# A change to a kernel

A Trainium2 kernel in raw Bass. Each change is traced through the code before it is run; then its result is given, and at the end why.

## The inputs

From the reference program:

~~~python
D_MODEL = 1024
BATCH = 1
SEQ = 1024
DEPTH = 2
N_META = 16
HEAD_DIM = 64
RWKV_HEADS = 8
RWKV_WIDTH = RWKV_HEADS * HEAD_DIM
DECAY_LORA = 64
ICLR_LORA = 64
GATE_LORA = 160
GN_EPS = 64e-5
MLA_HEADS = 8
QK_NOPE_DIM = 64
QK_ROPE_DIM = 32
V_HEAD_DIM = 64
Q_LORA_RANK = 256
KV_LORA_RANK = 256
ROPE_THETA = 10000.0
ATTN_BLOCK = 128
MLA_WIDTH = MLA_HEADS * V_HEAD_DIM
D_FF = 2816
CONV_WIDTH = 3
N_BRANCHES = 2
RWKV_COLS = 3 * RWKV_WIDTH + DECAY_LORA + ICLR_LORA + GATE_LORA
MLA_COLS = Q_LORA_RANK + KV_LORA_RANK + QK_ROPE_DIM
GATE_COLS = N_BRANCHES * D_MODEL
IN_COLS = RWKV_COLS + MLA_COLS + GATE_COLS
DEEPNORM_ALPHA = float((2 * DEPTH) ** 0.25)
DEEPNORM_BETA = float((8 * DEPTH) ** -0.25)
LN_EPS = 1e-5
RMS_EPS = 1e-6
kernel_name = "hybrid_rwkv7_mla_convffn_deepnorm"
~~~

The reference program's inputs, by name, type and shape:

~~~text
x: float32 [1, 1024, 1024]
meta_tokens: float32 [16, 1024]
ln_in_g: float32 [1024]
ln_in_b: float32 [1024]
w_in: float32 [2, 1024, 4416]
mu_shift: float32 [2, 1824]
w0: float32 [2, 512]
w_lora_up: float32 [2, 64, 512]
a0: float32 [2, 512]
a_lora_up: float32 [2, 64, 512]
g_lora_up: float32 [2, 160, 512]
k_k: float32 [2, 512]
k_a: float32 [2, 512]
r_k: float32 [2, 8, 64]
lnx_g: float32 [2, 512]
lnx_b: float32 [2, 512]
q_norm_g: float32 [2, 256]
w_uq: float32 [2, 256, 768]
kv_norm_g: float32 [2, 256]
w_uk: float32 [2, 256, 512]
w_uv: float32 [2, 256, 512]
w_proj_rwkv: float32 [2, 512, 1024]
w_proj_mla: float32 [2, 512, 1024]
w_out: float32 [2, 1024, 1024]
ln1_g: float32 [2, 1024]
ln1_b: float32 [2, 1024]
w_up: float32 [2, 1024, 5632]
conv_w: float32 [2, 3, 5632]
conv_b: float32 [2, 5632]
w_down: float32 [2, 2816, 1024]
ln2_g: float32 [2, 1024]
ln2_b: float32 [2, 1024]
~~~

## The kernel

This version passes the check below. Parts that the changes do not touch are left out, as marked.

~~~python
import itertools
import math
from contextlib import ExitStack
import concourse.bass as bass
from concourse import mybir
F32 = mybir.dt.float32
F32R = mybir.dt.float32r
ACT = mybir.ActivationFunctionType
ALU = mybir.AluOpType
AX = mybir.AxisListType
P = 128
DM = 1024
SEQ = 1024
META = 16
T = SEQ + META
DEPTH = 2
KD = DM // P
NB = 3
NW = 348
TP = NB * NW
# ... lines 21 to 40 left out
TD = T // 2
TQ = TD // 2
KF = FT // 2
MF = KD // 2
ORDER = (1, 3, 5, 6, 7, 4, 2)
RING = 14
NU = len(ORDER) * MF
# ... lines 48 to 51 left out
SB = 26
NBL = CH // SB
# ... lines 54 to 57 left out
    def __init__(self, sem, credit=0, step=1):
        self.sem, self.credit, self.step = sem, credit, step
    def of(self, n):
        return n * self.step + self.credit * self.step
    def give(self, eng):
        eng.sem_inc(self.sem, self.credit * self.step)
class Steps:
    def __init__(self, sem, names):
        self.sem, self.names, self.per, self.at = sem, list(names), len(names), 0
        assert len(set(self.names)) == self.per, self.names
    def give(self, eng):
        eng.sem_inc(self.sem, self.per)
    def did(self, ins, name):
        assert self.names[self.at] == name, (self.names[self.at], name)
        self.at = (self.at + 1) % self.per
        ins.then_inc(self.sem, 1)
    def of(self, i, name, back=0):
        value = i * self.per + (1 - back) * self.per + self.names.index(name) + 1
        assert not isinstance(value, int) or value > 0, (i, name, back)
        return value
class Phase:
    FIRST = 180
    LATE = 3
    def __init__(self, nc, *names):
        self.nc, self.names = nc, names
    def __enter__(self):
        self.stack = ExitStack()
        self.sems = [self.stack.enter_context(self.nc.semaphore(n, num=self.FIRST + i)) for i, n in enumerate(self.names)]
# ... lines 86 to 94 left out
def build(nc, a, out):
    ds = bass.ds
    cursor = [0]
    def place(name, shape, dt, at):
        n = 4
        for s in shape[1:]:
            n *= s
        t = nc.alloc_sbuf_tensor_at(name, shape, dt, offset=at)
        cursor[0] = at + (n + 31) // 32 * 32
        return t
    def after(name, shape, dt=F32):
        return place(name, shape, dt, cursor[0])
    cursor[0] = 16512
    h_hi = after("h_hi", [P, KD, TP], F32R)
    low_tiles_at = cursor[0]
    h_lo = after("h_lo", [P, KD, TP], F32R)
    w_at = cursor[0]
    w_raw = [after(f"w_raw{i}", [P, 1024]) for i in range(2)]
    w_hi, w_lo = [], []
# ... lines 114 to 117 left out
    ident = after("ident", [P, P])
    ones = after("ones", [P, P])
# ... lines 120 to 125 left out
    base = cursor[0]
    EPS_LN, EPS_RMS, EPS_GN, LN_SCALE = (consts[:, i:i + 1] for i in range(4))
    psum = nc.alloc_psum_tensor("psum", [P, 8, 512], F32)
    pset = [psum[:, 0:NB, 0:NW], psum[:, NB:2 * NB, 0:NW]]
    def dram(name, shape):
        return nc.dram_tensor(name, shape, F32, kind="Internal").ap()
# ... lines 132 to 145 left out
    V_QN, V_KN, V_L1G, V_L1B, V_L2G, V_L2B, V_CW = 43, 45, 47, 55, 63, 71, 79
    def chunks3(ap):
        return ap.rearrange("p (b n) -> p b n", b=NB)
    def two(ap):
        return ap.rearrange("p (b n) -> p b n", b=2)
    def nrange(n):
        return slice(n * NW, (n + 1) * NW)
    def product(bank, kt, lhs_hi, lhs_lo, rhs_hi, rhs_lo, ready=None):
        last = None
# ... lines 155 to 164 left out
    def two_products(his, los, high_ready, low_ready, sem):
        for k in range(KD):
            high_ready(k)
            for u in range(2):
                for q, half in enumerate((his, los)):
                    for n in range(NB):
                        nc.tensor.matmul(pset[u][:, n, :], wtile(half[u], KD)(k), h_hi[:, k, nrange(n)], start=(k == 0 and q == 0), stop=False)
            low_ready(k)
            for u in range(2):
                for n in range(NB):
                    last = nc.tensor.matmul(pset[u][:, n, :], wtile(his[u], KD)(k), h_lo[:, k, nrange(n)], start=False, stop=(k == KD - 1))
                if k == KD - 1:
                    sem(last, u)
    def keep_warm(bank, n):
        for _ in range(n):
            nc.tensor.matmul(psum[0:CH, bank, 0:4 * CH], ident[0:CH, 0:CH], pair_mask[:, :], start=True, stop=True)
    def product32(bank, pairs):
        last = None
# ... lines 183 to 189 left out
        for view, src in parts:
# ... lines 191 to 204 left out
        loaded0, loaded1, hi_done, split, used = s5
# ... lines 206 to 208 left out
    def wtile(slot, kt, w=P, off=0):
        return lambda k: slot[:, k * w + off:k * w + off + P]
# ... lines 211 to 266 left out
        acts, dves, pools = Steps(act_s, act_names), Steps(dve_s, dve_names), Steps(pool_s, pool_names)
# ... lines 268 to 468 left out
    def landing(name, l, n):
        return landings.enter_context(nc.semaphore(f"{name}{l}", num=Phase.FIRST - 1 - Phase.LATE * l - n))
# ... lines 471 to 473 left out
    def layer(l):
        w_in_v = a["w_in"][l].rearrange("(k p) n -> p k n", p=P)
        vecs = vecs_of[l]
# ... lines 477 to 481 left out
        latent = after("latent", [P, 2 * LT, TP])
        sq = [after(f"lat_sq{i}", [P, TP]) for i in range(2)]
        rs = after("lat_rs", [P, TP])
# ... lines 485 to 494 left out
        tiles = [("qn", 0), ("qn", 1), ("qn", 2), ("qn", 3), ("ra", 0), ("rb", 0), ("ra", 1), ("rb", 1),
                 ("kn", 0), ("kn", 1), ("kn", 2), ("kn", 3)]
# ... lines 497 to 508 left out
        with Phase(nc, "raw0_loaded", "raw1_loaded", "hi_done", "split", "used", "act_steps", "dve_steps", "pe_tile",
# ... lines 510 to 520 left out
            def _(sp):
# ... lines 522 to 561 left out
                for c in range(NC):
# ... lines 563 to 569 left out
                    if 2 <= c < 6:
                        e = c // 2 - 1
                        half, whole = ((qh0[e], q_d[e]), (kh0[e], k_d[e]))[c % 2]
# ... lines 573 to 580 left out
            def _(pool):
                for n in range(2):
                    nc.gpsimd.tensor_tensor(w_hi[n][:, :], w_raw[1 - n][:, :], consts[:, 4:5].broadcast_to([P, 1024]), ALU.mult).then_inc(hi_done, 1)
                    pool.wait_ge(hi_done, n + 1)
                    nc.gpsimd.tensor_tensor(w_lo[n][:, :], w_raw[1 - n][:, :], w_hi[n][:, :], ALU.subtract).then_inc(split, 1)
            @block.tensor
            def _(pe):
                def tile(u, t):
                    if u >= 3:
                        pe.wait_ge(split, u - 2)
                    product(pset[t % 2], KD, wtile(w_hi3[u % 3], KD), wtile(w_lo3[u % 3], KD), hk(h_hi), hk(h_lo)).then_inc(used, 1)
# ... lines 592 to 598 stand in the diff
                squares(3, 0)
                keep_warm(7, 2)
                pe.wait_ge(acts.sem, acts.of(0, "sq2"))
# ... lines 602 to 604 left out
                pe.wait_ge(acts.sem, acts.of(0, "sq3"))
# ... lines 606 to 623 left out
                for c in range(NC):
                    if c >= 2:
                        who = u_acts if c % 2 == 0 else u_dves
# ... lines 627 to 630 left out
                pe.wait_ge(u_acts.sem, u_acts.of(0, f"cp{copied[-1]}"))
                keep_warm(0, 4)
            @block.scalar
            def _(act):
# ... lines 635 to 640 stand in the diff
                    act.wait_ge(pe_tile, n)
                    if n == 2:
                        act.wait_ge(dves.sem, dves.of(0, "n1"))
                    acts.did(nc.scalar.activation(chunks3(rs[:, :]), pset[t % 2], ACT.Ln, bias=EPS_RMS, scale=1.0 / LORA), "ln_" + name)
# ... lines 645 to 942 left out
                def mine(name):
                    dve.wait_ge(dves.sem, dves.of(0, name))
# ... lines 945 to 1141 left out
        PQ = [slice(0, 4), slice(4, 8), slice(8, NC)]
# ... lines 1143 to 1366 left out
                def mine(name):
                    dve.wait_ge(dves.sem, dves.of(0, name))
# ... lines 1369 to 1659 left out
                def mine(name):
                    dve.wait_ge(dves.sem, dves.of(0, name))
# ... lines 1662 to 1738 left out
        TOP = 229344 - 4 * KD * TP
# ... lines 1740 to 1761 left out
        acc = place("acc", [P, KD, TP], F32, mid_at)
        ROW = (4 * (TP + 2) + 31) // 32 * 32
        low_row = [low_at + ROW * i for i in range(3)]
        tot = place("tot", [P, TP], F32, low_row[2])
        lrs = tot
# ... lines 1767 to 1773 left out
        NCONV = 2
        BACK_FIRST, BACK_LAST = (0, 4), (1, 5, 2, 6, 3, 7)
# ... lines 1776 to 1805 left out
        lsq = [place(f"lsq{i}", [P, TP], F32, TOP + ROW * i) for i in range(2)]
# ... lines 1807 to 1826 left out
        ring_d, _ = pieces("ring_d", 2, TOP + KF * PAIR)
        assert TOP + KF * PAIR + 4 * PAIR <= 229344
        ring_e, _ = pieces("ring_e", 1, low_row[1])
# ... lines 1830 to 1835 left out
        def slot_of(u):
# ... lines 1837 to 1843 stand in the diff
        low_tiles = place("low_tiles", [P, KD, TP], F32, low_tiles_at)
        low_view = [low_tiles[:, k, :] for k in range(KD)]
        cursor[0] = lsq_end
        sq_sum, sq_tmp, c_mean, dd, d_last, delta = low_view[0], low_view[1:3], low_view[3], low_view[5], low_view[6], low_view[7]
# ... lines 1848 to 1850 left out
        class ShiftedNorm:
            def __init__(self, sems, more, g_col, b_col, mean_bank, var_bank):
                self.pe = Steps(sems[0], ["C0", "C1", "C2", "mean", "sums", "var"])
                self.act = Steps(sems[1], [f"cc{b}" for b in range(NB)] + [f"sq{k}" for k in range(KD)] + ["dd", "ln", "rs"] + [f"hi{k}" for k in range(KD)] + more)
                dve = []
                for k in sorted(DEVIATED):
                    dve += [f"d{j}" for j in DEVIATED[k]] + [f"q{j}" for j in SUMMED.get(k, ())]
                dve += [f"d{KD - 1}", "delta", "s0", "s1", "v", "s2", "s3", "s4", "n0"]
                for k in range(KD):
                    if k + 1 < KD:
                        dve += ([f"s{k + 1}"] if k + 1 > 4 else []) + [f"n{k + 1}"]
                    dve += [f"lo{k}"]
                self.dve = Steps(sems[2], dve)
                self.g_col, self.b_col = g_col, b_col
                self.mean_bank, self.var_bank = mean_bank, var_bank
# ... lines 1866 to 1896 left out
            act.wait_ge(n.dve.sem, n.dve.of(0, "delta"))
# ... lines 1898 to 1900 left out
            act.wait_ge(n.act.sem, n.act.of(0, "ln"))
# ... lines 1902 to 1914 left out
        def shifted_dve(dve, n):
            stt = nc.vector.scalar_tensor_tensor
            def corrected(k):
                n.dve.did(nc.vector.tensor_tensor(acc[:, k, :], d_last[:, :] if k == KD - 1 else acc[:, k, :], delta[:, :], ALU.subtract), f"s{k}")
            def scaled(k):
                dve.wait_ge(n.dve.sem, n.dve.of(0, f"s{k}"))
                n.dve.did(stt(acc[:, k, :], acc[:, k, :], vecs[:, n.g_col + k:n.g_col + k + 1], lrs[:, :], ALU.mult, ALU.mult), f"n{k}")
            n.dve.did(nc.vector.tensor_tensor(d_last[:, :], acc[:, KD - 1, :], c_mean[:, :], ALU.subtract), f"d{KD - 1}")
            dve.wait_ge(n.pe.sem, n.pe.of(0, "mean"))
            n.dve.did(stt(chunks3(delta[:, :]), n.mean_bank, 1.0 / DM, chunks3(c_mean[:, :]), ALU.mult, ALU.subtract), "delta")
            dve.wait_ge(n.dve.sem, n.dve.of(0, "delta"))
            corrected(0)
            corrected(1)
            dve.wait_ge(n.act.sem, n.act.of(0, "dd"))
            dve.wait_ge(n.pe.sem, n.pe.of(0, "var"))
# ... lines 1930 to 1932 left out
            dve.wait_ge(n.act.sem, n.act.of(0, "rs"))
            scaled(0)
            for k in range(KD):
                if k + 1 < KD:
                    if k + 1 > 4:
                        corrected(k + 1)
# ... lines 1939 to 2048 stand in the diff
        pe_n = [f"{x_}{p}" for p in CONV for x_ in "gv"] + [f"{n}_{p}" for p in FAST for n in (PRODUCTS if p < LAST else LAST_ORDER)]
# ... lines 2050 to 2062 left out
        down_units = [(x, i, j) for x, i in enumerate(ORDER) for j in range(MF)]
# ... lines 2064 to 2069 left out
        def done_name(i, j):
            return f"x{i}_{KF - 1}" if j == MF - 1 else f"d{i}_{j}"
# ... lines 2072 to 2078 stand in the diff
                   "g_pe", "g_act", "g_dve", "g_all_in", "y_rest_in", "gate0_in", "gate1_in", "x_in", "x_rounded", "m0_steps", "m1_steps", "m_rounded", "next_up", "first_sum", "turned", "stored",
# ... lines 2080 to 2083 left out
            outs = Steps(sm[5], ["r0", "p0", "t0", "r1", "p1", "t1"])
            n1 = ShiftedNorm(sm[6:9], [f"acc{k}" for k in BACK_FIRST + BACK_LAST], V_L1G, V_L1B, pset[1], pset[0])
            loaded, hi_done, split = (Count(sm[9], 0, 16), Count(sm[10], 0, 16)), Count(sm[11]), Count(sm[12], 2)
# ... lines 2087 to 2093 stand in the diff
            f_out, early_split = sm[45:47], sm[47]
            slot_in, slot_hi, slot_lo = sm[48:51], Steps(sm[51], [f"w{u}" for u in range(NU)]), Steps(sm[52], [f"w{u}" for u in range(NU)])
            p_hi, p_sum, p_lo = Steps(sm[53], piece_n), Steps(sm[54], sum_n), Steps(sm[55], piece_n)
# ... lines 2097 to 2102 left out
            ga = Steps(sm[30], ["sq0", "sq1", "ln0", "sq2", "ln1", "sq3", "ln2", "ln3"]
                       + [f"rs{j}" for j in range(RT)] + [f"hi{j}" for j in range(RT)])
            gd = Steps(sm[31], [f"c{j}" for j in range(RT)] + ["n0", "b0", "g0"]
                       + [f"{n}{j + (n != 'lo')}" for j in range(RT - 1) for n in ("n", "b", "g", "lo")] + [f"lo{RT - 1}"])
            g_all_in, y_rest_in, gate_in, x_in, x_rounded = sm[32], sm[33], sm[34:36], sm[36], sm[37]
            m0s, m1s = Steps(sm[38], ["x", "z0", "z1"]), Steps(sm[39], ["m0", "z0", "lo0", "m1", "z1", "lo1"])
            m_rounded, next_up, first_sum, turned, stored = sm[40:45]
# ... lines 2110 to 2138 left out
            def _(sp):
# ... lines 2140 to 2262 left out
                if l + 1 < DEPTH:
                    sp.wait_ge(pdn.sem, pdn.of(0, done_name(2, 1)))
                    for s in range(2):
                        sp.dma_start(kview(KD)(w_raw[s]), first_unit(l + 1, s)).then_inc(next_in[s], 16)
                    for s in range(2):
                        sp.wait_ge(next_lo, s + 1)
                        sp.dma_start(kview(KD)(w_raw[s]), first_unit(l + 1, 2 + s)).then_inc(next_in[s], 16)
                    sp.wait_ge(next_lo, 3)
                    for dst, src in mixed_unit(l + 1):
                        sp.dma_start(dst, src).then_inc(next_in[0], 16)
# ... lines 2273 to 2283 stand in the diff
                m_used.give(pool)
# ... lines 2285 to 2324 left out
            def _(pe):
# ... lines 2326 to 2356 left out
                def fast_products(p):
                    first = p == NCONV
# ... lines 2359 to 2368 left out
                def down_product(u, tiles=range(KF)):
# ... lines 2370 to 2372 left out
                    if tiles[0] == 0:
                        pe.wait_ge(slot_lo.sem, slot_lo.of(0, f"w{u}"))
                        if u < 4:
                            if u == 1:
                                pe.wait_ge(evd.sem, evd.of(0, f"U2_{LAST}"))
# ... lines 2378 to 2384 stand in the diff
                        hi, lo, _ = ring_slot(x, k)
# ... lines 2386 to 2399 left out
                def mean(j):
# ... lines 2401 to 2477 left out
                    fast_products(p)
# ... lines 2479 to 2497 stand in the diff
                ga.give(act)
# ... lines 2499 to 2545 left out
                def taken(p, x_):
                    bank = pset["gv".index(x_)]
                    act.wait_ge(pes.sem, pes.of(0, f"{x_}{p}"))
                    acts.did(nc.scalar.activation(row(p, "u" + x_)[:, 2:TP + 2].rearrange("p (b n) -> p b n", b=NB), bank, ACT.Copy), f"r{x_}{p}")
                    if (p, x_) == (1, "g"):
                        region_free(act)
                    tap(p, x_, bank, lambda t: chunks3(t[:, :]))
# ... lines 2553 to 2659 left out
                slot_high(2)
# ... lines 2661 to 2666 stand in the diff
                            for k in range(3):
                                piece_high(x + 1, k)
                        if j == 3:
                            for k in range(3, KF):
# ... lines 2671 to 2684 stand in the diff
                dves.give(dve)
                ddn.give(dve)
                p_sum.give(dve)
                p_lo.give(dve)
                stt = nc.vector.scalar_tensor_tensor
# ... lines 2690 to 2697 left out
                for j in range(RT):
                    t = gt[j % 2]
                    def mine(name):
                        dve.wait_ge(gd.sem, gd.of(0, name))
# ... lines 2702 to 2848 left out
                def piece_sum(i, k):
                    src = {5: yq, 6: zq, 7: zq, 4: zq}[i]
                    dst = yq if i == 7 else xq
# ... lines 2852 to 2860 left out
                def down_taken(u):
                    x, i, j = down_units[u]
                    dve.wait_ge(pdn.sem, pdn.of(0, done_name(i, j)))
                    if x:
                        dve.wait_ge(ddn.sem, ddn.of(0, taken_name(ORDER[x - 1], j)))
                    else:
                        dve.wait_ge(n1.act.sem, n1.act.of(0, f"acc{j + MF}"))
                    b = down_bank(u)
# ... lines 2869 to 2878 stand in the diff
                conv(0, "g")
                for n in (2, 4):
                    for k in range(MF):
# ... lines 2882 to 2924 left out
                for u, (x, i, j) in enumerate(down_units):
                    if u:
                        down_taken(u - 1)
                    if x + 1 < len(ORDER):
# ... lines 2929 to 2934 left out
                                piece_low(x + 1, k)
# ... lines 2936 to 2952 stand in the diff
    landings.close()
def _shape_constants():
    import numpy as np
    f = np.float32
    half = ROPE // 2
# ... lines 2958 to 2996 left out
~~~

## The check

Each version is built for the chip and then run in the instruction-level simulator with its race detector on. The run must end, and the outputs must be finite and agree with the reference within bounds. A version can fail by a data race, a semaphore race, a deadlock, NaN or inf, wrong values, a read of memory that it has not written, or a refusal by the build. The simulator fills memory that was never written with NaN and refuses most reads of bytes that still belong to an earlier tile. The race detector takes semaphore waits and drains, with what follows from them, as order. Queue order serves between TensorE's matmuls and transposes, except in the row-tile case below; on another engine it does not order a compute instruction's write after an earlier compute instruction's read, whatever the distance. It also counts as data races, when nothing orders them, two engines on one PSUM bank and 32-partition quadrant, reads included; two matmuls from different row tiles of one tiling mode into one bank and quadrant; and two Pool instructions in which different Q7 cores both read or both write the same 16 partitions, the cores being counted from each operand's start partition. A wait on an engine's compute instruction covers its earlier compute instructions. Most reads of SBUF or PSUM bytes last written under another tensor's name are refused, padding included.

## Change 1, to the kernel above

~~~diff
--- before.py
+++ after.py
@@ -592,7 +592,8 @@
                 def squares(t, n):
                     product32(pset[t % 2], [(ones[:, :], sq[i][:, :]) for i in range(2)]).then_inc(pe_tile, 1)
                 pe.sem_inc(used, 2)
-                keep_warm(7, 2)
+                if l == 0:
+                    keep_warm(7, 2)
                 pe.wait_ge(acts.sem, acts.of(0, "sq0"))
                 tile(2, 2)
                 pe.wait_ge(acts.sem, acts.of(0, "sq1"))
@@ -635,6 +636,13 @@
                 acts.give(act)
                 def latent_tile(n, u, t, slot):
                     act.wait_ge(used, u + 1)
+                    if l and u < 2:
+                        for dst, kind, name in ((latent[:, n, :], ACT.Copy, "cp"), (sq[slot][:, :], ACT.Square, "sq")):
+                            for c in range(2):
+                                at, q = c * TD, (TD // 2, (TP - TD) // 2)[c]
+                                last = nc.scalar.activation(dst[:, at:at + 2 * q].rearrange("p (b n) -> p b n", b=2), psum[:, (4, 0)[u] + 2 * c:(4, 0)[u] + 2 * c + 2, 0:q], kind)
+                            acts.did(last, f"{name}{n}")
+                        return
                     acts.did(nc.scalar.activation(chunks3(latent[:, n, :]), pset[t % 2], ACT.Copy), f"cp{n}")
                     acts.did(nc.scalar.activation(chunks3(sq[slot][:, :]), pset[t % 2], ACT.Square), f"sq{n}")
                 def rms(t, n, name, bias):
@@ -1837,7 +1845,7 @@
             return slot_d if u == 2 else slots[u % 3]
         def ring_slot(x, k):
             return ring[(x * KF + k) % RING]
-        ot = [[place(f"ot{h}{i}", [P, 512], F32, base + 2048 * (8 * h + i)) for i in range(SEQ // P)] for h in range(2)]
+        ot = [[place(f"ot{h}{i}", [P, 512], F32, 2048 * (4 * h + i % 4) + (base if i < 4 else 16512)) for i in range(SEQ // P)] for h in range(2)]
         cursor[0] = lsq_end
         assert cursor[0] <= 229344, cursor[0]
         assert KD == 8
@@ -1939,110 +1947,346 @@
                     scaled(k + 1)
                 dve.wait_ge(n.act.sem, n.act.of(0, f"hi{k}"))
                 n.dve.did(stt(h_lo[:, k, :], acc[:, k, :], vecs[:, n.b_col + k:n.b_col + k + 1], h_hi[:, k, :], ALU.add, ALU.subtract), f"lo{k}")
-        class Norm:
-            def __init__(self, sems, before, more, g_col, b_col, mean_bank, var_bank, final=False):
-                self.pe = Steps(sems[0], ["mean"] + [f"v{k}" for k in range(KD)])
-                act_end, dve_end = [f"hi{k}" for k in range(KD)], ["n0"] + [f"{n}{k + (n == 'n')}" for k in range(KD - 1) for n in ("n", "lo")] + [f"lo{KD - 1}"]
+        COLS = (slice(0, TD), slice(TD, TP))
+        QUARTER = (TD // 2, (TP - TD) // 2)
+        half_row = [place(f"half{i}", [P, TP - TD if i < 4 else TD], F32, TOP + (4 * (TP - TD) + 31) // 32 * 32 * i) for i in range(9)]
+        e_tot, e_sqs, e_sqt, r_tot, r_mean, r_last, r_delta, r_dd = half_row[0], half_row[1], half_row[2:4], half_row[4], half_row[5], half_row[6], half_row[7], half_row[8]
+        sqs, sqt = e_sqs[:, 0:TD], [t[:, 0:TD] for t in e_sqt]
+        def quarters(ap):
+            return ap.rearrange("p (b n) -> p b n", b=2)
+        def acc_half(k, c):
+            return acc[:, k, COLS[c]]
+        def bank2(b, c):
+            return psum[:, b:b + 2, 0:QUARTER[c]]
+        def ones_half(bank, c, src, start, stop):
+            n = QUARTER[c]
+            for q in range(2):
+                last = nc.tensor.matmul(psum[:, bank + q, 0:n], ones[:, :], src[:, q * n:(q + 1) * n], start=start, stop=stop)
+            return last
+        class HalfNorm:
+            def __init__(self, sems, g_col, b_col, final):
+                self.pe = Steps(sems[0], ["e_mean", "e_var", "C", "mean", "sums", "var"])
+                act = [f"e_sq{k}" for k in range(KD)] + ["e_ln", "e_rs"] + [f"e_b{k}" for k in range(4)]
+                act += ["cc"] + [f"e_b{k}" for k in range(4, KD)] + ["sq0", "sq1", "sq2", "sq3", "sq4", "sq5"]
+                act += (["e_ev0_5", "e_ev0_7"] if final else []) + ["sq6"] + (["e_ev1_5", "e_ev1_7"] if final else [])
+                act += ["sq7", "dd", "ln", "rs"]
                 if final:
-                    act_end = [f"b{k}" for k in range(5)] + [x for n in range(3) for x in (f"ev0_{2 * n + 1}", f"b{5 + n}")] + ["ev0_7"]
-                    act_end += [f"ev1_{i}" for i in range(1, 8, 2)]
-                    dve_end = [f"n{k}" for k in range(5)] + [x for n in range(3) for x in (f"n{5 + n}", f"ev0_{2 * n}")] + ["ev0_6"]
-                    dve_end += [f"ev1_{i}" for i in range(0, 8, 2)]
-                self.act = Steps(sems[1], [f"sq{k}" for k in range(KD)] + ["ln", "rs"] + act_end + more)
-                self.dve = Steps(sems[2], before + [f"c{k}" for k in range(KD)] + dve_end)
-                self.final = final
-                self.g_col, self.b_col = g_col, b_col
-                self.mean_bank, self.var_bank = mean_bank, var_bank
+                    act += [f"b{k}" for k in range(5)] + ["ev0_1", "b5", "ev0_3", "b6", "b7", "ev1_1", "ev1_3"]
+                else:
+                    act += [f"b{k}" for k in range(KD)]
+                self.act = Steps(sems[1], act)
+                dve = [f"e_t{k}" for k in range(1, KD)] + ["e_c0", "e_c1"]
+                for k in range(2, KD):
+                    dve += [f"e_c{k}", f"e_q{k - 1}"]
+                dve += [f"e_q{KD - 1}", "t1", "t2", "t3"] + [f"e_n{k}" for k in range(4)] + ["t4"] + [f"e_n{k}" for k in range(4, KD)]
+                dve += [f"d{k}" for k in range(5)] + ["q1", "q2", "t5", "d5", "q3", "q4"]
+                dve += (["e_ev0_4", "e_ev0_6"] if final else ["e_lo0", "e_lo1"]) + ["t6", "d6", "q5", "q6"]
+                dve += (["e_ev1_4", "e_ev1_6"] if final else []) + ["d7", "delta"] + ([] if final else ["e_lo2"]) + ["s0", "v"]
+                dve += ["s1", "s2", "s3", "s4"] if final else [f"e_lo{k}" for k in range(3, KD)]
+                if final:
+                    dve += [f"n{k}" for k in range(4)] + ["s5", "n4", "s6", "n5", "ev0_0", "s7", "n6", "ev0_2", "n7", "ev1_0", "ev1_2"]
+                else:
+                    dve += ["n0", "s1", "n1"]
+                    for k in range(KD):
+                        dve += [f"lo{k}"] + ([f"s{k + 2}", f"n{k + 2}"] if k + 2 < KD else [])
+                self.dve = Steps(sems[2], dve)
+                self.g_col, self.b_col, self.final = g_col, b_col, final
         def mean_of_first(n):
             for c in range(NB):
                 nc.tensor.matmul(n.mean_bank[:, c, :], ones[:, :], tot[:, nrange(c)], start=True, stop=False)
-        def out_pe(pe, n, turned):
-            def turn(k, i):
-                return nc.tensor.transpose(psum[:, i, k % 4 * P:(k % 4 + 1) * P], acc[:, k, META + i * P:META + (i + 1) * P], ident[:, :])
-            for k in range(4):
+        def late_pe(pe, n, turned, u):
+            if u == 21:
+                pe.wait_ge(n.dve.sem, n.dve.of(0, f"e_t{KD - 1}"))
+                n.pe.did(ones_half(4, 1, e_tot, True, True), "e_mean")
+            if u == 23:
+                pe.wait_ge(n.dve.sem, n.dve.of(0, f"e_q{KD - 1}"))
+                n.pe.did(ones_half(6, 1, e_sqs, True, True), "e_var")
+            if u == 25:
+                pe.wait_ge(n.dve.sem, n.dve.of(0, "t3"))
+                n.pe.did(ones_half(4, 0, r_tot, True, True), "C")
+            if u in (26, 27) and n.final:
+                h = u - 26
+                for i in range(4, 8):
+                    if h == 0:
+                        pe.wait_ge(n.act.sem, n.act.of(0, "cc"))
+                    else:
+                        pe.wait_ge(n.act.sem, n.act.of(0, f"e_b{KD - 1}"))
+                        who = (n.dve, n.act)[i % 2]
+                        pe.wait_ge(who.sem, who.of(0, f"e_ev0_{i}"))
+                    for k in range(4):
+                        last = turn(4 * h + k, i, i)
+                    last.then_inc(turned, 1)
+        def turn(k, i, bank):
+            return nc.tensor.transpose(psum[:, bank, k % 4 * P:(k % 4 + 1) * P], acc[:, k, META + i * P:META + (i + 1) * P], ident[:, :])
+        def late_act(act, n, turned, u):
+            def evict(h):
+                for i in (5, 7):
+                    act.wait_ge(turned, 4 * h + i - 3)
+                    if h == 0:
+                        act.wait_ge(p_lo.sem, p_lo.of(0, f"4_{KF - 1}"))
+                    n.act.did(nc.scalar.activation(ot[h][i][:, :], psum[:, i, :], ACT.Copy), f"e_ev{h}_{i}")
+            def normal(k):
+                act.wait_ge(n.dve.sem, n.dve.of(0, f"e_n{k}"))
+                if not n.final and k == 0:
+                    act.wait_ge(p_lo.sem, p_lo.of(0, f"2_{KF - 1}"))
+                dst = acc_half(k, 1) if n.final else h_hi[:, k, COLS[1]]
+                n.act.did(nc.scalar.activation(dst, acc_half(k, 1), ACT.Identity, bias=vecs[:, n.b_col + k:n.b_col + k + 1]), f"e_b{k}")
+            if u == 21:
+                for k in range(KD):
+                    act.wait_ge(n.dve.sem, n.dve.of(0, f"e_c{k}"))
+                    if k >= 3:
+                        act.wait_ge(n.dve.sem, n.dve.of(0, f"e_q{k - 2}"))
+                    n.act.did(nc.scalar.activation((e_sqt[k % 2] if k else e_sqs)[:, :], acc_half(k, 1), ACT.Square), f"e_sq{k}")
+            if u == 23:
+                act.wait_ge(n.pe.sem, n.pe.of(0, "e_var"))
+                n.act.did(nc.scalar.activation(quarters(e_tot[:, :]), bank2(6, 1), ACT.Ln, bias=EPS_LN, scale=1.0 / DM), "e_ln")
+                act.wait_ge(n.act.sem, n.act.of(0, "e_ln"))
+                n.act.did(nc.scalar.activation(e_tot[:, :], e_tot[:, :], ACT.Exp, scale=-0.5), "e_rs")
+            if u == 24:
+                for k in range(4):
+                    normal(k)
+            if u == 25:
+                act.wait_ge(n.pe.sem, n.pe.of(0, "C"))
+                n.act.did(nc.scalar.activation(quarters(r_mean[:, :]), bank2(4, 0), ACT.Copy, scale=1.0 / (4 * P)), "cc")
+                for k in range(4, KD):
+                    normal(k)
+                for k in range(3):
+                    squared(act, n, k)
+            if u == 26:
+                for k in range(3, 6):
+                    squared(act, n, k)
+                if n.final:
+                    evict(0)
+            if u == 27:
+                squared(act, n, 6)
+                if n.final:
+                    evict(1)
+        def squared(act, n, k):
+            act.wait_ge(n.dve.sem, n.dve.of(0, f"d{k}"))
+            if k >= 3:
+                act.wait_ge(n.dve.sem, n.dve.of(0, f"q{k - 2}"))
+            n.act.did(nc.scalar.activation((sqt[k % 2] if k else sqs)[:, :], r_last[:, :] if k == KD - 1 else acc_half(k, 0), ACT.Square), f"sq{k}")
+        def late_dve(dve, n, turned, u):
+            tt, stt = nc.vector.tensor_tensor, nc.vector.scalar_tensor_tensor
+            def mine(name):
+                dve.wait_ge(n.dve.sem, n.dve.of(0, name))
+            def summed_square(name, sq, before):
+                dve.wait_ge(n.act.sem, n.act.of(0, sq))
+                if before is not None:
+                    mine(before)
+                total_, one = (e_sqs, e_sqt) if name[0] == "e" else (sqs, sqt)
+                n.dve.did(tt(total_[:, :], total_[:, :], one[int(name[-1]) % 2][:, :], ALU.add), name)
+            def total(k):
+                if k > 1:
+                    mine(f"t{k - 1}")
+                if k > 3:
+                    dve.wait_ge(ddn.sem, ddn.of(0, taken_name(2, k - 4)))
+                if k == 4:
+                    dve.wait_ge(n.pe.sem, n.pe.of(0, "C"))
+                n.dve.did(tt(r_tot[:, :], acc_half(0, 0) if k == 1 else r_tot[:, :], acc_half(k, 0), ALU.add), f"t{k}")
+            def scaled(k):
+                dve.wait_ge(n.act.sem, n.act.of(0, "e_rs"))
+                n.dve.did(stt(acc_half(k, 1), acc_half(k, 1), vecs[:, n.g_col + k:n.g_col + k + 1], e_tot[:, :], ALU.mult, ALU.mult), f"e_n{k}")
+            def deviated(k):
+                if k == 0:
+                    dve.wait_ge(n.act.sem, n.act.of(0, "cc"))
+                mine(f"t{max(k, 4)}")
+                n.dve.did(tt(acc_half(k, 0), acc_half(k, 0), r_mean[:, :], ALU.subtract), f"d{k}")
+            def evict(h):
+                for i in (4, 6):
+                    dve.wait_ge(turned, 4 * h + i - 3)
+                    if h == 0:
+                        dve.wait_ge(p_lo.sem, p_lo.of(0, f"4_{KF - 1}"))
+                    n.dve.did(nc.vector.tensor_copy(ot[h][i][:, :], psum[:, i, :]), f"e_ev{h}_{i}")
+            if u == 20:
+                dve.wait_ge(p_lo.sem, p_lo.of(0, f"7_{KF - 1}"))
+                dve.wait_ge(ddn.sem, ddn.of(0, taken_name(7, MF - 1)))
+                for k in range(1, KD):
+                    if k > 1:
+                        mine(f"e_t{k - 1}")
+                    n.dve.did(tt(e_tot[:, :], acc_half(0, 1) if k == 1 else e_tot[:, :], acc_half(k, 1), ALU.add), f"e_t{k}")
+            if u == 21:
+                dve.wait_ge(n.pe.sem, n.pe.of(0, "e_mean"))
+                for k in range(KD):
+                    n.dve.did(stt(quarters(acc_half(k, 1)), bank2(4, 1), -1.0 / DM, quarters(acc_half(k, 1)), ALU.mult, ALU.add), f"e_c{k}")
+                    if k >= 2:
+                        summed_square(f"e_q{k - 1}", f"e_sq{k - 1}", f"e_q{k - 2}" if k > 2 else None)
+                summed_square(f"e_q{KD - 1}", f"e_sq{KD - 1}", f"e_q{KD - 2}")
+            if u == 24:
+                dve.wait_ge(ddn.sem, ddn.of(0, taken_name(4, MF - 1)))
+                for k in range(1, 4):
+                    total(k)
+                for k in range(4):
+                    scaled(k)
+            if u == 25:
+                total(4)
+                for k in range(4, KD):
+                    scaled(k)
+                for k in range(5):
+                    deviated(k)
+                summed_square("q1", "sq1", None)
+                summed_square("q2", "sq2", "q1")
+            if u == 26:
+                total(5)
+                deviated(5)
+                summed_square("q3", "sq3", "q2")
+                summed_square("q4", "sq4", "q3")
+                if n.final:
+                    evict(0)
+                else:
+                    for k in range(2):
+                        low_half(dve, n, k, "e_")
+            if u == 27:
+                total(6)
+                deviated(6)
+                summed_square("q5", "sq5", "q4")
+                summed_square("q6", "sq6", "q5")
+                if n.final:
+                    evict(1)
+        def low_half(dve, n, k, e):
+            c = 1 if e else 0
+            dve.wait_ge(n.act.sem, n.act.of(0, f"{e}b{k}"))
+            n.dve.did(nc.vector.scalar_tensor_tensor(h_lo[:, k, COLS[c]], acc_half(k, c), vecs[:, n.b_col + k:n.b_col + k + 1], h_hi[:, k, COLS[c]],
+                                                     ALU.add, ALU.subtract), f"{e}lo{k}")
+        def next_part(s, c, k, w, x, first, last):
+            n = QUARTER[c]
+            for q in range(2):
+                at = c * TD + q * n
+                ins = nc.tensor.matmul(psum[:, (4, 0)[s] + 2 * c + q, 0:n], wtile(w[s], KD)(k), x[:, k, at:at + n], start=first, stop=last)
+            return ins
+        def tail_pe(pe, n, turned, next_lo, next_up):
+            def high_parts(s, ks):
+                for k in ks:
+                    for w in (w_hi, w_lo):
+                        next_part(s, 1, k, w, h_hi, k == 0 and w is w_hi, False)
+            pe.wait_ge(n.dve.sem, n.dve.of(0, "t6"))
+            if n.final:
+                for x_, i in (("dve", 4), ("act", 5)):
+                    who = {"dve": n.dve, "act": n.act}[x_]
+                    pe.wait_ge(who.sem, who.of(0, f"e_ev1_{i}"))
+            ones_half(4, 0, r_tot, True, False)
+            if not n.final:
+                pe.wait_ge(next_lo, 2)
+                pe.wait_ge(n.act.sem, n.act.of(0, f"e_b{KD - 1}"))
+                high_parts(0, range(4))
+            pe.wait_ge(ddn.sem, ddn.of(0, taken_name(2, MF - 1)))
+            n.pe.did(ones_half(4, 0, acc_half(KD - 1, 0), False, True), "mean")
+            pe.wait_ge(n.dve.sem, n.dve.of(0, "q6"))
+            n.pe.did(ones_half(0, 0, sqs, True, False), "sums")
+            if n.final:
+                keep_warm(2, 2)
+            else:
+                high_parts(0, range(4, KD))
+            pe.wait_ge(n.act.sem, n.act.of(0, "sq7"))
+            n.pe.did(ones_half(0, 0, sqt[1], False, True), "var")
+            if n.final:
+                keep_warm(2, 10)
+                pe.wait_ge(n.act.sem, n.act.of(0, "e_ev1_7"))
+                pe.wait_ge(n.dve.sem, n.dve.of(0, "e_ev1_6"))
+                for k in range(KD):
+                    pe.wait_ge(n.act.sem, n.act.of(0, f"b{k}"))
+                    for i in range(4):
+                        last = turn(k, i, ((2, 3, 6, 7), (0, 1, 4, 5))[k // 4][i])
+                        if k % 4 == 3:
+                            last.then_inc(turned, 1)
+                return
+            high_parts(1, range(KD))
+            for k in range(KD):
+                pe.wait_ge(n.dve.sem, n.dve.of(0, f"e_lo{k}"))
+                for s in range(2):
+                    next_part(s, 1, k, w_hi, h_lo, False, k == KD - 1)
+            pe.wait_ge(n.dve.sem, n.dve.of(0, "v"))
+            for k in range(KD):
                 pe.wait_ge(n.act.sem, n.act.of(0, f"b{k}"))
-                for i in range(SEQ // P):
-                    last = turn(k, i)
-                    if k == 3:
-                        last.then_inc(turned, 1)
-            for i in range(SEQ // P):
-                who = (n.dve, n.act)[i % 2]
-                pe.wait_ge(who.sem, who.of(0, f"ev0_{i}"))
-                for k in range(4, KD):
-                    pe.wait_ge(n.act.sem, n.act.of(0, f"b{k}"))
-                    last = turn(k, i)
-                last.then_inc(turned, 1)
-        def out_act(act, n, turned):
-            def biased(k):
+                for s in range(2):
+                    for w in (w_hi, w_lo):
+                        next_part(s, 0, k, w, h_hi, k == 0 and w is w_hi, False)
+                pe.wait_ge(n.dve.sem, n.dve.of(0, f"lo{k}"))
+                for s in range(2):
+                    last = next_part(s, 0, k, w_hi, h_lo, False, k == KD - 1)
+                    if k == KD - 1:
+                        last.then_inc(next_up, 1)
+            pe.wait_ge(next_up, 2)
+        def tail_act(act, n, turned):
+            squared(act, n, 7)
+            act.wait_ge(n.dve.sem, n.dve.of(0, "delta"))
+            n.act.did(nc.scalar.activation(r_dd[:, :], r_delta[:, :], ACT.Square), "dd")
+            act.wait_ge(n.dve.sem, n.dve.of(0, "v"))
+            n.act.did(nc.scalar.activation(r_tot[:, :], r_tot[:, :], ACT.Ln, bias=EPS_LN), "ln")
+            act.wait_ge(n.act.sem, n.act.of(0, "ln"))
+            n.act.did(nc.scalar.activation(r_tot[:, :], r_tot[:, :], ACT.Exp, scale=-0.5), "rs")
+            def normal(k):
                 act.wait_ge(n.dve.sem, n.dve.of(0, f"n{k}"))
-                n.act.did(nc.scalar.activation(acc[:, k, :], acc[:, k, :], ACT.Identity, bias=vecs[:, n.b_col + k:n.b_col + k + 1]), f"b{k}")
-            def taken(h, i):
-                act.wait_ge(turned, h * (SEQ // P) + i + 1)
-                n.act.did(nc.scalar.activation(ot[h][i][:, :], psum[:, i, :], ACT.Copy), f"ev{h}_{i}")
+                dst = acc_half(k, 0) if n.final else h_hi[:, k, COLS[0]]
+                n.act.did(nc.scalar.activation(dst, acc_half(k, 0), ACT.Identity, bias=vecs[:, n.b_col + k:n.b_col + k + 1]), f"b{k}")
+            def evict(h, i):
+                act.wait_ge(turned, 8 + 4 * h + i + 1)
+                n.act.did(nc.scalar.activation(ot[h][i][:, :], psum[:, ((2, 3, 6, 7), (0, 1, 4, 5))[h][i], :], ACT.Copy), f"ev{h}_{i}")
+            if not n.final:
+                for k in range(KD):
+                    normal(k)
+                return
             for k in range(5):
-                biased(k)
-            for m in range(3):
-                taken(0, 2 * m + 1)
-                biased(5 + m)
-            taken(0, 7)
-            for i in range(1, 8, 2):
-                taken(1, i)
-        def out_dve(dve, n, turned):
+                normal(k)
+            evict(0, 1)
+            normal(5)
+            evict(0, 3)
+            normal(6)
+            normal(7)
+            evict(1, 1)
+            evict(1, 3)
+        def tail_dve(dve, n, turned):
+            tt, stt = nc.vector.tensor_tensor, nc.vector.scalar_tensor_tensor
+            def mine(name):
+                dve.wait_ge(n.dve.sem, n.dve.of(0, name))
+            def corrected(k):
+                n.dve.did(tt(acc_half(k, 0), r_last[:, :] if k == KD - 1 else acc_half(k, 0), r_delta[:, :], ALU.subtract), f"s{k}")
             def scaled(k):
-                n.dve.did(nc.vector.scalar_tensor_tensor(acc[:, k, :], acc[:, k, :], vecs[:, n.g_col + k:n.g_col + k + 1], lrs[:, :], ALU.mult, ALU.mult), f"n{k}")
-            def taken(h, i):
-                dve.wait_ge(turned, h * (SEQ // P) + i + 1)
-                n.dve.did(nc.vector.tensor_copy(ot[h][i][:, :], psum[:, i, :]), f"ev{h}_{i}")
-            for k in range(5):
-                scaled(k)
-            for m in range(3):
-                scaled(5 + m)
-                taken(0, 2 * m)
-            taken(0, 6)
-            for i in range(0, 8, 2):
-                taken(1, i)
-        def norm_pe(pe, n):
-            for c in range(NB):
-                last = nc.tensor.matmul(n.mean_bank[:, c, :], ones[:, :], acc[:, KD - 1, nrange(c)], start=False, stop=True)
-            n.pe.did(last, "mean")
-            keep_warm(6, 2)
+                mine(f"s{k}")
+                n.dve.did(stt(acc_half(k, 0), acc_half(k, 0), vecs[:, n.g_col + k:n.g_col + k + 1], r_tot[:, :], ALU.mult, ALU.mult), f"n{k}")
+            def evict(h, i):
+                dve.wait_ge(turned, 8 + 4 * h + i + 1)
+                n.dve.did(nc.vector.tensor_copy(ot[h][i][:, :], psum[:, ((2, 3, 6, 7), (0, 1, 4, 5))[h][i], :]), f"ev{h}_{i}")
+            dve.wait_ge(ddn.sem, ddn.of(0, taken_name(2, MF - 1)))
+            n.dve.did(tt(r_last[:, :], acc_half(KD - 1, 0), r_mean[:, :], ALU.subtract), "d7")
+            dve.wait_ge(n.pe.sem, n.pe.of(0, "mean"))
+            n.dve.did(stt(quarters(r_delta[:, :]), bank2(4, 0), 1.0 / DM, quarters(r_mean[:, :]), ALU.mult, ALU.subtract), "delta")
+            if not n.final:
+                low_half(dve, n, 2, "e_")
+            mine("delta")
+            corrected(0)
+            dve.wait_ge(n.act.sem, n.act.of(0, "dd"))
+            dve.wait_ge(n.pe.sem, n.pe.of(0, "var"))
+            n.dve.did(stt(quarters(r_tot[:, :]), bank2(0, 0), 1.0 / DM, quarters(r_dd[:, :]), ALU.mult, ALU.subtract), "v")
+            if n.final:
+                for k in range(1, 5):
+                    corrected(k)
+                dve.wait_ge(n.act.sem, n.act.of(0, "rs"))
+                for k in range(4):
+                    scaled(k)
+                corrected(5)
+                scaled(4)
+                corrected(6)
+                scaled(5)
+                evict(0, 0)
+                corrected(7)
+                scaled(6)
+                evict(0, 2)
+                scaled(7)
+                evict(1, 0)
+                evict(1, 2)
+                return
+            for k in range(3, KD):
+                low_half(dve, n, k, "e_")
+            dve.wait_ge(n.act.sem, n.act.of(0, "rs"))
+            scaled(0)
+            corrected(1)
+            scaled(1)
             for k in range(KD):
-                pe.wait_ge(n.act.sem, n.act.of(0, f"sq{k}"))
-                for c in range(NB):
-                    last = nc.tensor.matmul(n.var_bank[:, c, :], ones[:, :], lsq[k % 2][:, nrange(c)], start=(k == 0), stop=(k == KD - 1))
-                n.pe.did(last, f"v{k}")
-            keep_warm(7, 6 if n.final else 8)
-        def norm_act(act, n):
-            for k in range(KD):
-                act.wait_ge(n.dve.sem, n.dve.of(0, f"c{k}"))
-                if k >= 2:
-                    act.wait_ge(n.pe.sem, n.pe.of(0, f"v{k - 2}"))
-                n.act.did(nc.scalar.activation(lsq[k % 2][:, :], acc[:, k, :], ACT.Square), f"sq{k}")
-            act.wait_ge(n.pe.sem, n.pe.of(0, f"v{KD - 1}"))
-            n.act.did(nc.scalar.activation(chunks3(lrs[:, :]), n.var_bank, ACT.Ln, bias=EPS_LN, scale=1.0 / DM), "ln")
-            act.wait_ge(n.act.sem, n.act.of(0, "ln"))
-            n.act.did(nc.scalar.activation(lrs[:, :], lrs[:, :], ACT.Exp, scale=-0.5), "rs")
-            for k in range(0 if n.final else KD):
-                act.wait_ge(n.dve.sem, n.dve.of(0, f"n{k}"))
-                n.act.did(nc.scalar.activation(h_hi[:, k, :], acc[:, k, :], ACT.Identity, bias=vecs[:, n.b_col + k:n.b_col + k + 1]), f"hi{k}")
-        def norm_dve(dve, n, other=None):
-            stt = nc.vector.scalar_tensor_tensor
-            dve.wait_ge(n.pe.sem, n.pe.of(0, "mean"))
-            for k in range(KD):
-                n.dve.did(stt(chunks3(acc[:, k, :]), n.mean_bank, -1.0 / DM, chunks3(acc[:, k, :]), ALU.mult, ALU.add), f"c{k}")
-                if other is not None:
-                    other(k)
-            dve.wait_ge(n.act.sem, n.act.of(0, "rs"))
-            if n.final:
-                return
-            def scaled(k):
-                n.dve.did(stt(acc[:, k, :], acc[:, k, :], vecs[:, n.g_col + k:n.g_col + k + 1], lrs[:, :], ALU.mult, ALU.mult), f"n{k}")
-            scaled(0)
-            for k in range(KD):
-                if k + 1 < KD:
-                    scaled(k + 1)
-                dve.wait_ge(n.act.sem, n.act.of(0, f"hi{k}"))
-                n.dve.did(stt(h_lo[:, k, :], acc[:, k, :], vecs[:, n.b_col + k:n.b_col + k + 1], h_hi[:, k, :], ALU.add, ALU.subtract), f"lo{k}")
+                low_half(dve, n, k, "")
+                if k + 2 < KD:
+                    corrected(k + 2)
+                    scaled(k + 2)
         CONV, FAST = range(NCONV), range(NCONV, FT)
         LAST_ORDER = ("P1", "P6", "P5", "P2", "P7", "P3", "P4")
         LAST = FT - 1
@@ -2072,7 +2316,7 @@
         def taken_name(i, j):
             return f"d{i}_{j}_{len(TARGETS[i]) - 1}"
         def down_bank(u):
-            return (0, 2, 4, 6)[u % 4]
+            return (0, 2, 4, 6)[u % 4] if u < 20 else (0, 2)[u % 2]
         with Phase(nc, "m_raw0_loaded", "m_raw1_loaded", "m_hi_done", "m_split", "m_used", "o_steps", "n1_pe", "n1_act", "n1_dve",
                    "raw0_loaded", "raw1_loaded", "hi_done", "split", "early_in", "pe_steps", "act_steps", "dve_steps", "pads", "x_rest_in",
                    "n2_pe", "n2_act", "n2_dve", "next0_in", "next1_in", "next_hi", "next_lo", "ab_done", "pe_down", "dve_down",
@@ -2087,7 +2331,7 @@
             early_in = sm[13]
             pes, acts, dves = Steps(sm[14], pe_n), Steps(sm[15], act_n), Steps(sm[16], dve_n)
             pads, x_rest_in = sm[17:19]
-            n2 = Norm(sm[19:22], [f"t{m}" for m in range(1, KD - 1)], [], V_L2G, V_L2B, pset[0], pset[1], l + 1 == DEPTH)
+            n2 = HalfNorm(sm[19:22], V_L2G, V_L2B, l + 1 == DEPTH)
             next_in, next_hi, next_lo = sm[22:24], sm[24], sm[25]
             ab_done = sm[26]
             pdn, ddn = Steps(sm[27], pdn_n), Steps(sm[28], ddn_n)
@@ -2273,11 +2517,12 @@
                     sp.wait_ge(next_in[0], 16 * 7)
                     sp.wait_ge(next_in[1], 16 * 2)
                 else:
-                    for h in range(2):
-                        for i in range(SEQ // P):
-                            who = (n2.dve, n2.act)[i % 2]
-                            sp.wait_ge(who.sem, who.of(0, f"ev{h}_{i}"))
-                            sp.dma_start(out[0, i * P:(i + 1) * P, h * 512:(h + 1) * 512], ot[h][i][:, :]).then_inc(stored, 16)
+                    for tiles, e in ((range(4, 8), "e_"), (range(4), "")):
+                        for h in range(2):
+                            for i in tiles:
+                                who = (n2.dve, n2.act)[i % 2]
+                                sp.wait_ge(who.sem, who.of(0, f"{e}ev{h}_{i}"))
+                                sp.dma_start(out[0, i * P:(i + 1) * P, h * 512:(h + 1) * 512], ot[h][i][:, :]).then_inc(stored, 16)
                     sp.wait_ge(stored, 16 * 2 * (SEQ // P))
             @block.gpsimd
             def _(pool):
@@ -2378,7 +2623,7 @@
                             else:
                                 pe.wait_ge(evd.sem, evd.of(0, (f"C21_{LAST}", "", f"C12_{LAST}", f"C12_{LAST}")[0 if down_bank(u) == 6 else 2]))
                         else:
-                            pe.wait_ge(ddn.sem, ddn.of(0, taken_name(*down_units[u - 4][1:])))
+                            pe.wait_ge(ddn.sem, ddn.of(0, taken_name(*down_units[u - (4 if u < 22 else 2)][1:])))
                     for k in tiles:
                         if j == 0:
                             pe.wait_ge(p_lo.sem, p_lo.of(0, f"{i}_{k}"))
@@ -2479,19 +2724,11 @@
                 for tiles in (range(6), range(6, KF)):
                     for u in range(2):
                         down_product(u, tiles)
+                n2.pe.give(pe)
                 for u in range(2, NU):
+                    late_pe(pe, n2, turned, u)
                     down_product(u)
-                n2.pe.give(pe)
-                pe.wait_ge(n2.dve.sem, n2.dve.of(0, f"t{KD - 2}"))
-                mean_of_first(n2)
-                pe.wait_ge(ddn.sem, ddn.of(0, taken_name(*down_units[-1][1:])))
-                norm_pe(pe, n2)
-                if l + 1 < DEPTH:
-                    pe.wait_ge(next_lo, 2)
-                    two_products(w_hi, w_lo, lambda k: pe.wait_ge(n2.act.sem, n2.act.of(0, f"hi{k}")), lambda k: pe.wait_ge(n2.dve.sem, n2.dve.of(0, f"lo{k}")), lambda last, s: last.then_inc(next_up, 1))
-                    pe.wait_ge(next_up, 2)
-                else:
-                    out_pe(pe, n2, turned)
+                tail_pe(pe, n2, turned, next_lo, next_up)
             @block.scalar
             def _(act):
                 acts.give(act)
@@ -2661,6 +2898,7 @@
                 gated(LAST)
                 carried(0)
                 carried(1)
+                n2.act.give(act)
                 for u, (x, i, j) in enumerate(down_units):
                     if x + 1 < len(ORDER):
                         if j == 2:
@@ -2671,14 +2909,13 @@
                                 piece_high(x + 1, k)
                     if 3 <= u + 2 < NU:
                         slot_high(u + 2)
-                for s in range(2 if l + 1 < DEPTH else 0):
-                    act.wait_ge(next_in[s], 16)
-                    act.wait_ge(pdn.sem, pdn.of(0, done_name(2, 2)))
-                    nc.scalar.activation(w_hi[s][:, :], w_raw[s][:, :], ACT.Copy).then_inc(next_hi, 1)
-                n2.act.give(act)
-                norm_act(act, n2)
-                if l + 1 == DEPTH:
-                    out_act(act, n2, turned)
+                    if u == NU - 1 and l + 1 < DEPTH:
+                        for s in range(2):
+                            act.wait_ge(next_in[s], 16)
+                            act.wait_ge(pdn.sem, pdn.of(0, done_name(2, 2)))
+                            nc.scalar.activation(w_hi[s][:, :], w_raw[s][:, :], ACT.Copy).then_inc(next_hi, 1)
+                    late_act(act, n2, turned, u)
+                tail_act(act, n2, turned)
             @block.vector
             def _(dve):
                 stt = nc.vector.scalar_tensor_tensor
@@ -2869,10 +3106,6 @@
                     for q, (first, c) in enumerate(TARGETS[i]):
                         t = acc[:, j + MF * first, c * TD:(c + 1) * TD].rearrange("p (b n) -> p b n", b=2)
                         ddn.did(nc.vector.tensor_tensor(t, t, psum[:, b:b + 2, 0:TQ], ALU.add), f"d{i}_{j}_{q}")
-                def summed(m):
-                    if m > 1:
-                        dve.wait_ge(n2.dve.sem, n2.dve.of(0, f"t{m - 1}"))
-                    n2.dve.did(nc.vector.tensor_tensor(tot[:, :], acc[:, 0, :] if m == 1 else tot[:, :], acc[:, m, :], ALU.add), f"t{m}")
                 for n in (1, 3):
                     for k in range(MF):
                         token_sum(n, k)
@@ -2936,17 +3169,9 @@
                         if j == 3:
                             for k in range(3, KF):
                                 piece_low(x + 1, k)
-                    elif j == 0:
-                        dve.wait_ge(ddn.sem, ddn.of(0, taken_name(4, MF - 1)))
-                        for m in range(1, MF):
-                            summed(m)
-                    else:
-                        dve.wait_ge(ddn.sem, ddn.of(0, taken_name(2, j - 1)))
-                        summed(MF + j - 1)
+                    late_dve(dve, n2, turned, u)
                 down_taken(NU - 1)
-                norm_dve(dve, n2)
-                if l + 1 == DEPTH:
-                    out_dve(dve, n2, turned)
+                tail_dve(dve, n2, turned)
     for l in range(DEPTH):
         layer(l)
     nc.all_engine_barrier(sems_to_clear=range(Phase.FIRST - Phase.LATE * DEPTH, Phase.FIRST))
~~~

### Trace

1. The hunks, in order.
   - Layer-entry PE: `keep_warm(7, 2)` now runs only when `l == 0`.
   - `latent_tile`: for `l and u < 2`, ACT reads `psum` banks `(4, 0)[u] + 2 * c` and the next one instead of `pset[t % 2]`.
   - `ot`: tiles 4-7 move to byte 16512 (the bytes of `h_hi`); tiles 0-3 stay at `base`.
   - `Norm` and its helpers are replaced by `HalfNorm`, `late_*` and `tail_*`, with nine `half_row` tiles at `TOP`. Column half 1 is normalised during the last down units. `next_part` puts the next layer's units 0 and 1 in four two-bank groups.
   - `down_bank` uses banks 0 and 2 from u = 20, and its reuse wait changes at u = 22.
   - The output DMAs are reordered; `n2.act.give` moves ahead of the ACT loop and `n2.pe.give` ahead of the PE loop.
   - `summed` and the `t{m}` steps go, with their waits; `late_dve` takes their place.

2. Sizes. TP = 3·348 = 1044, T = 1040, TD = 520, `QUARTER` = (260, 262). `MF` = 4 and `NU` = 28. Each matmul of `ones_half` and `next_part` is at most 262 columns, inside a 2 KiB bank. `TOP` = 229344 − 33408 = 195936. The half-row stride is 2112, so the ninth tile starts at 212832 and ends at 214912, below 229344. The `ot` tiles at 16512 end at 32896, inside the 33408 bytes of `h_hi`.

3. Does the order of `Steps` names match the calls, since `did` asserts it?
   - DVE, u = 20: `e_t1..7`. At u = 21: `e_c0, e_c1, e_c2, e_q1, ..., e_c7, e_q6, e_q7`. At u = 24: `t1..t3, e_n0..3`. At u = 25: `t4, e_n4..7, d0..4, q1, q2`. At u = 26: `t5, d5, q3, q4`, then the pair of evictions or `e_lo0, e_lo1`. At u = 27: `t6, d6, q5, q6`. The tail begins `d7, delta`. This is the list.
   - ACT: `e_sq0..7, e_ln, e_rs, e_b0..3, cc, e_b4..7, sq0..2`, then `sq3..5`, `sq6`, `sq7`, `dd, ln, rs`. This also matches.

4. Can the interleaving deadlock? PE at u = 21 waits `e_t7`, which DVE issues at its u = 20 after `down_taken(19)`. ACT's `e_sq` waits `e_c`, which needs `e_mean` from PE u = 21. PE at u = 25 waits `t3`, issued after `down_taken(23)`. Each producer needs only earlier down units, so no cycle appears in the printed waits.

5. Are the late banks free? Units 20, 21, 22, 23 use banks 0, 2, 0, 2. Units 20 and 21 wait for takers of 16 and 17, which had banks 0 and 2; unit 22 waits for 20. Bank 4 belonged to u = 18 and bank 6 to u = 19. `e_t7` follows `taken_name(7, MF - 1)`, u = 19, so `e_mean` in 4-5 and `e_var` in 6-7 land on read banks. `C` in 4-5 waits `t3`, which follows all `e_c` reads on DVE. The transposes into 4-7 wait `cc`, which also comes after `e_ln`. These are ordered.

6. Where does the tail leave the next layer's first two units? `next_part` writes `(4, 0)[s] + 2 * c + q`. Unit 0 occupies banks 4, 5 (half 0) and 6, 7 (half 1); unit 1 occupies banks 0, 1 and 2, 3. The removed `two_products` left unit 0 in `pset[0]` (banks 0-2) and unit 1 in `pset[1]` (banks 3-5). The new ACT branch reads the same groups as `next_part` writes: u = 0 from banks 4-7, u = 1 from banks 0-3. The widths, 2·260 then 2·262, cover 1044, so the values agree.

7. Does the entry of layer 1 protect these new places? PE there runs `pe.sem_inc(used, 2)`, skips the warm-up (which would overwrite bank 7), then `pe.wait_ge(acts.sem, acts.of(0, "sq0"))`, then `tile(2, 2)`. That tile is `product(pset[t % 2], ...)` with t = 2, so it writes `pset[0]`, banks 0, 1, 2. Which ACT step last reads those banks? In the old layout, `sq0` read unit 0 from `pset[0]`, and the wait was exact. In the new one, `sq0` reads banks 4-7, while `cp1` and `sq1` read banks 0-3.

8. Could the order of the ACT calls close this? The calls of `latent_tile` are left out. In the old layout `tile(2, 2)` took `pset[0]` right after `sq0`, so n = 0 was the unit in `pset[0]`, that is unit 0. The separate later wait on `sq1` shows that n = 1 follows n = 0. ACT thus runs `cp0, sq0` over banks 4-7, gives the `sq0` count, and then starts four activations over banks 0-3.

9. Could another wait stand between `sq0` and the matmuls? The printed lines are consecutive: the wait on `sq0`, `tile(2, 2)`, then the wait on `sq1`. In `tile`, `pe.wait_ge(split, u - 2)` applies only for u >= 3. No `ready` is passed to `product`. The `next_up` wait in the previous phase orders PE's own writes, not ACT's later reads. So nothing orders PE's writes in banks 0-2 after ACT's `cp1` and `sq1`.

10. Is it a true conflict? Matmul output covers all 128 partitions of banks 0-2, and ACT reads the same quadrants and the same bytes. The Trainium skill's PSUM page states that hardware does not arbitrate a TensorE write against a ScalarE read of one bank and quadrant; it reports a collision and wrong data follow. The detector does not need them to meet in time. The following `squares(3, 0)` into banks 3-5 comes after `sq1` and is safe; only `tile(2, 2)` is exposed.

11. Ranking. Layer 0's tail shows no fault in the printed waits. At the start of layer 1, `tile(2, 2)` overwrites unit 1 while ACT may be reading it, on every schedule without an ordering edge. If the overwrite came first the values would also be wrong, but the race should be reported first. The forecast is a data race on PSUM banks 0-2 between PE and ACT.

Verdict before the run: it fails with a data race (chance of passing: 7 in 100).

### Result

The version failed with a data race.

~~~text
PsumBankConflict: PSUM bank conflict (core 0): PE WRITE(psum) and the earlier Activation READ(psum) both use PSUM bank 0, partitions 0-31, and nothing orders them: the earlier instruction is Activation instruction #991 and engine PE is only synchronized with Activation instructions through #990.
Prior Instruction I-21982 : ACT Activation wait:S[used]>=2 out=[dt.float32@latent_21485_set+1044:[[4176, 128], [1, 520]]] in=[dt.float32@psum_set:[[4096, 128], [512, 2], [1, 260]], 0, 1, 0] func=ActivationFunctionType.Copy 
Current Instruction I-21617 :  PE Matmult wait:S[act_steps]>=15 out=[dt.float32@psum_set:[[4096, 128], [1, 348]]] in=[dt.float32r@h_hi_49_set:[[8352, 128], [1, 348]], dt.float32r@w_hi2_66_set:[[1024, 128], [1, 128]]] start_tensor_calc=True stop_tensor_calc=False tile_size=(128, 128) tile_position=(0, 0) 
~~~

## Trying a fix

Steps 7 to 9 found it: Activation #991, behind `S[used]>=2`, is the first half of `cp1`, writing at latent+1044 from bank 0. The matmul of `tile(2, 2)` waits only for `sq0`, #990. In layer 1 it must wait for `sq1`; layer 0 can keep `sq0`.

~~~diff
--- before.py
+++ after.py
@@ -595,5 +595,5 @@
                 if l == 0:
                     keep_warm(7, 2)
-                pe.wait_ge(acts.sem, acts.of(0, "sq0"))
+                pe.wait_ge(acts.sem, acts.of(0, "sq1" if l else "sq0"))
                 tile(2, 2)
                 pe.wait_ge(acts.sem, acts.of(0, "sq1"))
~~~

The count of `sq1` covers `cp0`, `sq0`, `cp1` and `sq1`, so every read of banks 0 to 7 precedes `tile(2, 2)`. No cycle is likely: those steps need `used` at 2, which PE gives before the wait, and the two `sq` slots differ. The later `sq1` wait only repeats. The main risk is a second fault hidden later in layer 1, above all in the final tail or in the bytes shared by `ot` and `half_row`. Chance of passing: 85 in 100.

The patched version passed the check.

The run confirms that nothing else stopped the version; it was not run on a chip. The patch cures the fault and leaves layer 0 as it was. It gives up, in layer 1, any overlap of `tile(2, 2)` with `cp1` and `sq1`. "must wait for `sq1`" holds only while unit 1 sits in banks 0-3. That "the two `sq` slots differ" rests on left-out calls of `latent_tile`. The later `sq1` wait repeats in layer 1 only; layer 0 still needs it. The phrase "the bytes shared by `ot` and `half_row`" is loose: `ot` tiles 4-7 lie on the bytes of `h_hi`, and the `half_row` tiles start far above them, at 195936. The other hunks passed together; none was tested alone.

## Why change 1 failed

The deciding rule is that two engines may not touch one PSUM bank and quadrant unordered. It stands in the check's description and in the Trainium skill's PSUM page, which says colliding reads mostly return wrong data. Before the change unit 0 lay in `pset[0]`, so the wait on `sq0` covered the last reads of banks 0-2. A chip could be harmed: PE is released as ACT turns to unit 1, and could also overwrite what ACT has yet to read (not run).

The trace in hindsight. Steps 7 to 9 decided it, and they hold. Step 1 is inexact on one point: of `ot` tiles 0-3 only those of h = 0 keep their place, while those of h = 1 move from `base` + 16384 to `base` + 8192 onward; this plays no part in the fault. Step 3 is incomplete for the final layer: DVE also makes `e_ev1_4` and `e_ev1_6` at u = 27, and ACT makes `e_ev0_5` and `e_ev0_7` before `sq6` and `e_ev1_5` and `e_ev1_7` after it; the name lists hold them in these places. Step 8 inferred the call order from left-out lines, and the message confirms it. The question in step 9, whether another wait stood between, is settled by the message too. The trace named no second fault, and the run of the patched version showed none. What steps 3 to 5 close, the step names, waits and banks of the late units, is unchanged in the patched version.

To carry over. When a change moves which PSUM banks hold results carried into the next phase, recheck each wait at that phase's entry: the next matmul must be ordered after the last access by another engine to the very banks, in the same quadrants, that it overwrites.
